# A change to a kernel

A Trainium2 kernel in raw Bass. Each change is traced through the code before it is run; then its result is given, and at the end why.

## The inputs

From the reference program:

~~~python
D_MODEL = 1024
BATCH = 1
SEQ = 256
DEPTH = 2
PLE_DIM = 256
DIFF_HEADS = 8
DIFF_HEAD_DIM = 64
DIFF_V_DIM = 2 * DIFF_HEAD_DIM
MLA_HEADS = 8
MLA_Q_RANK = 384
MLA_KV_RANK = 256
MLA_NOPE_DIM = 64
MLA_ROPE_DIM = 32
MLA_V_DIM = 64
ROPE_THETA = 10000.0
REL_BUCKETS = 32
REL_MAX_DIST = 128
DENSE_FF = 2816
N_EXPERTS = 8
TOP_K = 2
EXPERT_FF = 3584
EXPERT_BLOCK = 128
Q_BLOCK = 128
EPS = 1e-5
DEEPNORM_ALPHA = (2.0 * DEPTH) ** 0.25
DEEPNORM_BETA = (8.0 * DEPTH) ** -0.25
N_DENSE = (DEPTH + 1) // 2
N_MOE = DEPTH // 2
DIFF_Q_COLS = DIFF_HEADS * 2 * DIFF_HEAD_DIM
DIFF_K_COLS = DIFF_HEADS * 2 * DIFF_HEAD_DIM
DIFF_V_COLS = DIFF_HEADS * DIFF_V_DIM
GATE_COLS = 2 * D_MODEL
IN_SIZES = (DIFF_Q_COLS, DIFF_K_COLS, DIFF_V_COLS, MLA_Q_RANK, MLA_KV_RANK, MLA_ROPE_DIM, GATE_COLS)
IN_SPLIT_IDX = [sum(IN_SIZES[:j + 1]) for j in range(len(IN_SIZES) - 1)]
IN_COLS = sum(IN_SIZES)
D_FF = 2816
A_CHUNK = 128
A_GROUPS = 4
A_GROUP_DIM = 128
B_WINDOW = 128
C_HEADS = 4
def setup_inputs(seed=0):
    out = dict(first_inputs(seed))
    for name, value in second_inputs(seed + 1).items():
        if name != "x":
            out[name + "_2"] = value
    return out
def setup_inputs(seed=0):
    import zlib
    import numpy as np
    out = dict(_drawn_inputs(seed))
    spreads = {}
    factors = {'mla_kv_norm_g': 3.198, 'attn_sinks_2': 3.117, 'b_gate': 4.577}
    for name, (base, spread) in spreads.items():
        noise = np.random.default_rng([zlib.crc32(name.encode()), seed]).standard_normal(out[name].shape)
        drawn = base * np.exp(spread * noise) if base else spread * noise
        out[name] = __import__('jax').numpy.asarray(drawn.astype(out[name].dtype))
    for name, factor in factors.items():
        out[name] = (out[name] * factor).astype(out[name].dtype)
    return out
~~~

## The kernel

This version passes the check below. Parts that the changes do not touch are left out, as marked.

~~~python
import math
from contextlib import ExitStack
import numpy as np
import concourse.bass as bass
from concourse import mybir
F32 = mybir.dt.float32
I32 = mybir.dt.int32
U32 = mybir.dt.uint32
ALU = mybir.AluOpType
ACT = mybir.ActivationFunctionType
AX = mybir.AxisListType.X
P = 128
SEQ = 256
HALVES = SEQ // P
D = 1024
KT = D // P
LAYERS = 2
ALPHA = (2.0 * LAYERS) ** 0.25
LN_EPS, RMS_EPS = 1e-5, 1e-6
HEADS = 8
DENSE_FF, EXPERT_FF, EXPERTS = 2816, 3584, 8
Q_RANK, KV_RANK, ROPE, NOPE, MLA_V = 384, 256, 32, 64, 64
HALF_ROPE = ROPE // 2
MLA_QK = NOPE + ROPE
LATENT = Q_RANK + KV_RANK + ROPE
BUCKETS, MAX_DIST = 32, 128
MAPS1 = HEADS + HEADS // 2
MAPS2 = HEADS // 2
PAIRS1 = HEADS // 2
BIAS_JOBS = 4
BLOCK_ROWS = P // BUCKETS
GROUPS1 = P // BLOCK_ROWS
LAM_INIT = [0.8 - 0.6 * math.exp(-0.3 * i) for i in range(LAYERS)]
MAGIC = 1.5 * 2.0 ** 23
TWO_PI = (6.28125, 0.0019350051879882812, 3.019916050561733e-07)
PI_DOWN = 3.1415925
D_FF = 2816
A_GROUPS = 4
C_HEADS, C_V = 4, 256
SWA_DIM = 64
FF_STEP = 256
UNIT = 3 * KT * FF_STEP
UP = 2 * KT * FF_STEP
GEMM = KT * 512
SLOTS = 4
FFN_STEPS = DENSE_FF // FF_STEP
DOWN_UNITS = (FFN_STEPS + 1) // 2
FOLDS_AHEAD = 2 * 7
FFN_UNITS = FFN_STEPS + DOWN_UNITS
EXPERT_UNIT = 3 * KT * P
EXPERT_UP = 2 * KT * P
# ... lines 52 to 57 stand in the diff
BLOCK2 = MOE_START
LAYER2 = 2 * FFN_UNITS + MIX2
FFN2_START = BLOCK2 + FFN_UNITS + MIX2
DENSE = 0
assert DENSE_FF == D_FF and LAYER2 % SLOTS == 0 and EXPERT_UNITS % ROUND == 0 and ROUND * EXPERT_UNIT <= SLOTS * UNIT
MAP = P + 2 * P
NEG = -1e30
COLS1 = dict(b_gate=0, subln=16, q_norm=17, kv_norm=20)
COLS2 = dict(ffn1=0, mix=8, b_gate=16, v_norm=40, ret=44, ffn2=52)
N_COLS1, N_COLS2 = 22, 60
START_LOADS = 8
CAP = 5 * SEQ * 2 // EXPERTS // 4
GROUPS = 2
STRIP = P // GROUPS
def t5_thresholds():
    n = np.arange(0, 4 * MAX_DIST)
    exact = BUCKETS // 2
    ratio = np.maximum(n, 1).astype(np.float32) / np.float32(exact)
    large = exact + (np.log(ratio) / np.float32(math.log(MAX_DIST / exact)) * np.float32(BUCKETS - exact)).astype(np.int32)
    bucket = np.where(n < exact, n, np.minimum(large, BUCKETS - 1))
    return [int(np.argmax(bucket >= b)) for b in range(1, BUCKETS)]
def order(*names):
    return {name: i for i, name in enumerate(names)}
def attention_order(maps, between, name):
    out = []
    for i in range(maps + 3):
        out += [f"{name}{n}" for n in between[i]]
        if i < maps:
            out.append(f"scores{i}")
        if 0 <= i - 2 < maps:
            out.append(f"turn{i - 2}")
        if 0 <= i - 3 < maps:
            out.append(f"values{i - 3}")
    return out
def spread(*counts):
    ends = np.cumsum(counts)
    return [range(end - count, end) for end, count in zip(ends, counts)]
C_GATES = spread(0, 0, 1, 0, 1, 0, 0)
SEVENS = order("a_u", "b_q", "c_q", "c_k", "c_v0", "c_v1", "c_g0", "c_g1", "gate_a0", "gate_a1", "gate_b0", "gate_b1", "gate_c0", "gate_c1",
               "branch_c0", "branch_c1")
def ended(*names):
    return [part for name in names for part in (name, f"{name}_end")]
GATES1 = spread(1, 1, 1, 1, 1, 1, 1, 1, 1, 2, 2, 2, 1, 0, 0)
QKV_SEVENS = order("dq0", "dq1", "dk0", "dk1", "dv0", "dv1")
def halves_of(*names):
    return [part for name in names for part in (name, f"{name}_end")]
JOBS1 = [order(
# ... lines 105 to 108 left out
    "ple_proj0", "ple_proj1", "x_turn1", *last) for with_bias, last in (
# ... lines 110 to 150 left out
        self.sem, self.per = sem, per
# ... lines 152 to 158 left out
def build(nc, a, out):
    with ExitStack() as ctx:
        def sb(name, words, dtype=F32):
            return ctx.enter_context(nc.sbuf_tensor(name, [P, words], dtype))
        ring = sb("weight_ring", SLOTS * UNIT)
# ... lines 164 to 171 left out
        routing = sb("routing", HALVES * EXPERTS * 8)
# ... lines 173 to 191 left out
        extra = [ring[:, n * UNIT + GEMM:(n + 1) * UNIT] for n in range(SLOTS)]
# ... lines 193 to 214 left out
        reached = [ring[:, n * UNIT + GEMM:n * UNIT + GEMM + 4 * MAP].rearrange("p (c k) -> p c k", c=4) for n in range(2)]
        bias_rows = [ring[:, n * UNIT + GEMM:n * UNIT + GEMM + 4 * MAP].rearrange("p (r k) -> p r k", r=4) for n in range(2, 4)]
# ... lines 217 to 226 left out
        gate1 = [ring[:, n * UNIT + GEMM:(n + 1) * UNIT].rearrange("p (k t) -> p k t", k=KT) for n in range(2)]
# ... lines 228 to 231 left out
        router = view(60, KT * EXPERTS + EXPERTS + 3 * P)
# ... lines 233 to 285 left out
        slot_of, pick = (view(24 + n * 2 * EXPERTS / 256, 2 * EXPERTS, "p (h e) -> p h e", h=HALVES) for n in range(2))
        mask = routing[:, 64:80].rearrange("p (h e) -> p h e", h=HALVES)
        mask2 = routing[:, 80:96].rearrange("p (h e) -> p h e", h=HALVES)
        top_gate = routing[:, 48:64].rearrange("p (h e) -> p h e", h=HALVES)
        def new(name):
            return ctx.enter_context(nc.semaphore(name))
        loaded = [new(f"slot{i}_loaded") for i in range(SLOTS)]
        unit_used = new("unit_used")
        start_loaded = new("start_loaded")
        x_loaded = [new(f"x_part{i}_loaded") for i in range(KT // 2)]
        once = Signals(new, "once_", consts=3, setup=19, lam_sum=1, lam_exp=1, trig=2, bias=HEADS, ind=2 + 2 * GROUPS1, bias_moved=2 * BIAS_JOBS * 16,
                       tables_loaded=16, sinks=LAYERS, tops=6, top_exp=1, pick=10, masked=5, slotted=2,
                       row_loaded=16, g=2, stored=32)
        def attention(jobs):
            return dict(biased=2 * jobs, maxed=2 * jobs, negated=jobs, exped=4 * jobs, inverse=jobs,
                        weighed=4 * jobs, turned=jobs, values=jobs)
        f = Signals(new, "first_", full=len(JOBS1[0]), eps_added=7, **attention(MAPS1), lam_weight=8,
                    latent=2, latent_sq=4, latent_rs=2, latent_n=4, cqT=3, ckvT=2, q_rows=2, kv_rows=4, rope_tmp=16,
                    kcat=4, q_rot=4, qT=2, kT=2, qkv_copied=6, o_sq=4, o_rs=1, o_n=2, oT=2,
                    bias_rows=BIAS_JOBS, gate=16, sigmoid=16, m_tmp=2, mT=4, mix=2, ln_stats=8, ln_aggr=4, ln_rs=4, ln_n=4, x=4,
                    norm_rows=32, turned_x=4, ple_loaded=32, ple_rows=2, ple_sig=2, embedded=4)
        s = Signals(new, "second_", full=len(JOBS2), eps_added=9, **attention(MAPS2), sink_diff=4, sink_exp=4, sink_added=4,
                    params=32, sq=6, rs=6, n=6, turned_act=24, turned_dve=24, av=1, av_sq=2, av_rs=1, av_n=2, ws=1, uT=1,
                    ya_tmp=4, yaT=1, bkv=3, bk_moved=32, cqw=1, ckw=1, cg=1, scT=4, state=1,
                    o_stats=8, o_aggr=8, o_rs=2, o_n=8, yc=2, ycT=8, gate=24, m_tmp=4, mT=6, mix=2,
                    mix_tokens=8, mix_weights=4 * len(SEVENS), first_copied=len(SEVENS), merged=7 * len(SEVENS))
        qkv = Signals(new, "qkv_", summed=4 + 4 * len(QKV_SEVENS), merged=7 * len(QKV_SEVENS))
        moe = Signals(new, "expert_", hidden=EXPERT_UNITS, silu=EXPERT_UNITS, gated=EXPERT_UNITS, taken=4)
        expert_loaded = [new(f"expert_unit{q}_loaded") for q in range(ROUND)]
        expert_used = new("expert_unit_used")
        route = Signals(new, "route_", hot=2, turned=1, gathered=1, columns=1, copied_act=2, copied_dve=3,
                        y_turned=2, scattered=2, cleared=1)
        ffn = Signals(new, "ffn_", hidden=1, silu=2 * FFN_STEPS + 1, gated=FFN_STEPS + 1, token_sum=4, weight_sum=4 * (FFN_STEPS - 1),
                      folded=7 * (FFN_STEPS - 1), down_sum=8 * FFN_STEPS, paired=FFN_STEPS - 4, summed=7, taken=11)
        def slot(c, k_tiles, width):
            base = (c % SLOTS) * UNIT
            return ring[:, base:base + k_tiles * width].rearrange("p (k n) -> p k n", k=k_tiles)
        def landed(c, turns):
            return loaded[c % SLOTS], 16 * (c // SLOTS + 1) + 16 * turns
        def up_weights(c):
            return slot(c, 2 * KT, FF_STEP).rearrange("p (m k) n -> p m k n", m=2)
        def down_weights(c0, p):
            base = (c0 + FFN_STEPS + p // 2) % SLOTS * UNIT + p % 2 * 2 * D
            return ring[:, base:base + 2 * D].rearrange("p (i n) -> p i n", i=2)
        def up_group(u, j, m):
            at = j * SEQ + m * P
            return psum[:, 4 * (1 - u % 2) + at // 512, at % 512:at % 512 + P]
        def up_groups(u, j):
            at = j * SEQ
# ... lines 335 to 343 stand in the diff
        def early_gate():
            return banks(JOBS1[1], "rank")[:, 1]
        def banks(jobs, name):
            b = 2 * FIXED_PAIR.get(name, jobs[name] % 4)
            return psum[:, b:b + 2]
        def merged(l, name):
            return s["merged"].by(l, 7 * SEVENS[name] + 7)
        def mix_weights(name, j):
            n = SEVENS[name]
            return extra[2 * (n % 2) + j // 2][:, j % 2 * GEMM // 4:(j % 2 + 1) * GEMM // 4]
        def mix_terms(name):
            if name in ("c_g0", "c_g1"):
                return cg_terms
            return early_terms if SEVENS[name] < SEVENS["gate_a0"] else late_terms
        def qkv_merged(name):
            return qkv["merged"].by(0, 7 * QKV_SEVENS[name] + 7)
        def qkv_weights(name, j):
            n = QKV_SEVENS[name]
            return extra[2 * (n % 2) + j // 2][:, j % 2 * GEMM // 4:(j % 2 + 1) * GEMM // 4]
        block = ctx.enter_context(nc.Block())
        @block.sync
        def _(sp):
            def load(c, turns, source, words=GEMM):
                if not (isinstance(turns, int) and c + SLOTS * turns < SLOTS):
                    sp.wait_ge(unit_used, c - SLOTS + 1 + SLOTS * turns)
                base = (c % SLOTS) * UNIT
                sp.dma_start(ring[:, base:base + words], source).then_inc(loaded[c % SLOTS], 16)
            def load_ffn(name, n, c0, turns):
                for u in range(FFN_STEPS):
                    load(c0 + u, turns, a[name + "_up"][(n * FFN_STEPS + u) * P:(n * FFN_STEPS + u + 1) * P, :])
                for d in range(DOWN_UNITS):
                    words = 2 * D * min(2, FFN_STEPS - 2 * d)
                    load(c0 + FFN_STEPS + d, turns, a[name + "_down"][(n * DOWN_UNITS + d) * P:(n * DOWN_UNITS + d + 1) * P, 0:words], words)
            for i in range(KT // 2):
                for place, name, words in ((arena, "xT", 2 * SEQ), (ring, "first_wide", 2 * 512)):
                    last = i == KT // 2 - 1 and name == "first_wide"
                    sp.dma_start(place[:, i * words:(i + 1) * words], a[name][0:P, i * words:(i + 1) * words]).then_inc(loaded[0] if last else x_loaded[i], 16)
            narrow = {1: ("latent1", KT * (LATENT - 512)), 8: ("w_uq", 3 * 768), 9: ("w_ukv", 2 * D), MIX1: ("ple_proj", 2 * D)}
            c = 0
            for l in range(LAYERS):
                wide = 0
                for u in range(MIX1 + PLE):
                    if c == 0:
                        wide += 1
                    elif u in narrow:
                        name, words = narrow[u]
                        load(c, 0, a[name][l * P:(l + 1) * P, :], words)
                    else:
                        at = l * 18 + (33 - wide if l == 1 and wide >= 16 else wide)
                        load(c, 0, a["first_wide"][at * P:(at + 1) * P, :])
                        wide += 1
                    c += 1
                    if c == 2:
                        sp.wait_ge(start_loaded, 16 * START_LOADS)
                    if c == SLOTS:
                        sp.dma_start(x_rows[:], a["x_rows"][:, :]).then_inc(start_loaded, 16)
# ... lines 400 to 412 stand in the diff
                with sp.Fori(0, ROUNDS) as g:
                    load_round(e, g)
            sp.wait_ge(expert_used, EXPERTS * EXPERT_UNITS)
            for l in range(LAYERS):
                turns = l * (LAYER2 // SLOTS)
                load_ffn("ffn1", l, BLOCK2, turns)
                for view_, name in ((wsT, "spatial_w"), (bs, "spatial_b")):
                    sp.dma_start(view_, a[name][bass.ds(l * P, P), :].rearrange("p (g t) -> p g t", g=A_GROUPS)).then_inc(s["params"].sem, 16)
                wide = 0
                for u in range(MIX2):
                    c = BLOCK2 + FFN_UNITS + u
                    if u == 3:
                        load(c, turns, a["swa_kv"][bass.ds(l * P, P), :], KT * 256)
                    else:
                        load(c, turns, a["second_wide"][bass.ds((l * (MIX2 - 1) + wide) * P, P), :])
                        wide += 1
                load_ffn("ffn2", l, FFN2_START, turns)
            sp.wait_ge(*s["mix"].by(LAYERS - 1))
            sp.dma_start(last_row, a["final_norm"][:, :]).then_inc(once["row_loaded"].sem, 16)
            for h in range(HALVES):
                sp.wait_ge(*once["g"].by(0, h + 1))
                sp.dma_start(out[h * P:(h + 1) * P, :], xn[:, h]).then_inc(once["stored"].sem, 16)
            sp.wait_ge(*once["stored"].by(0))
        @block.gpsimd
        def _(pool):
            def root(sig, l, name, added, o, mean, eps):
                at = 2 * HEADS * (1 if eps == LN_EPS else 2)
                nc.gpsimd.tensor_tensor(out=o, in0=mean, in1=consts[:, at:at + o.shape[1]], op=ALU.add).then_inc(sig["eps_added"].sem, 1)
                pool.wait_ge(*sig["eps_added"].by(l, added))
                nc.gpsimd.tensor_tensor(out=o, in0=o, in1=consts[:, 0:o.shape[1]], op=ALU.pow).then_inc(sig[name].sem, 1)
            def latent_roots(l):
                for n in range(2):
                    pool.wait_ge(*f["latent_sq"].by(l, 2 * n + 2))
                    root(f, l, "latent_rs", n + 1, rs[:, 2 * n:2 * n + 2], sq[:, 2 * n:2 * n + 2], LN_EPS)
            def half_root(l, n, h, added):
                pool.wait_ge(*s["sq"].by(l, 2 * n + h + 1))
                root(s, l, "rs", added, rs[:, h:h + 1], sq[:, h:h + 1], RMS_EPS)
            def layernorm_root(l, n, h):
                pool.wait_ge(*f["ln_aggr"].by(l, 2 * n + h + 1))
                root(f, l, "ln_rs", 4 + 2 * n + h, rs[:, h:h + 1], mean_var[:, h:h + 1, 1], LN_EPS)
            for n, value in enumerate((-0.5, LN_EPS, RMS_EPS)):
                nc.gpsimd.memset(consts[:, 2 * HEADS * n:2 * HEADS * (n + 1)], value).then_inc(once["consts"].sem, 1)
            pool.wait_ge(*once["consts"].by(0))
            for l in range(LAYERS):
                latent_roots(l)
                if l == 0:
                    pool.wait_ge(*once["bias"].by(0))
# ... lines 460 to 497 left out
        def _(pe):
            open_units = [0]
            def count_unit(m):
                if open_units[0]:
                    m.then_inc(unit_used, open_units[0])
# ... lines 503 to 522 left out
            def turn_rows(jobs, name, source, tiles, first):
                for n in range(tiles):
                    for h in range(HALVES):
                        m = pe.transpose(pair(jobs, name)[:, n * SEQ + h * P:n * SEQ + (h + 1) * P],
                                         source[:, h, first + n * P:first + (n + 1) * P], ident[:])
# ... lines 528 to 544 left out
            def network(which, c0, turns, begin=None, finish=None):
                def whole_unit():
# ... lines 547 to 549 left out
                    for h in range(1 if begin is None else HALVES):
# ... lines 551 to 553 left out
                        for i in range(2):
# ... lines 555 to 561 left out
                            if h == 1 or begin is None:
                                if i == 0:
                                    mm.then_inc(ffn["hidden"].sem, 1)
                                else:
                                    mm.then_inc(unit_used, 1)
                def up_unit(u, q, t):
# ... lines 568 to 587 left out
                    mm.then_inc(unit_used, 1)
                whole_unit()
                pe.wait_ge(*ffn["token_sum"].by(which))
                with pe.Fori(0, 2) as g:
                    for q in range(1, 1 + SLOTS):
                        up_unit(SLOTS * g + q, q, turns + g)
                for u in (FFN_STEPS - 2, FFN_STEPS - 1):
                    up_unit(u, u, turns)
                def down(p, name):
                    b, first, second = down_weights(c0, p), hidden[:, 2 * p], hidden[:, 2 * p + 1]
                    t, hs = down_sum[p % 4], hidden_sum[p % 4]
                    lo, hi = slice(0, 512), slice(512, D)
                    bank, lhs, rhs = dict(
                        P1=(2, first[:, 0:P], b[:, 0, lo]), P6=(3, hs[:, 1], t[:, 1]), P2=(0, second[:, 0:P], b[:, 1, lo]),
                        P7=(1, hs[:, 2], t[:, 2]), P5=(4, hs[:, 0], t[:, 0]), P3=(5, hs[:, 3], b[:, 1, hi]),
                        P4=(7, second[:, P:SEQ], t[:, 3]))[name]
                    return pe.matmul(psum[:, bank], lhs, rhs, start=p == 0, stop=p == FFN_STEPS - 1, skip_group_check=True)
                for p in range(FFN_STEPS - 4):
                    pe.wait_ge(*landed(c0 + FFN_STEPS + p // 2, turns))
                    pe.wait_ge(*ffn["down_sum"].by(which, 8 * p + 8))
                    for name in ("P1", "P6", "P2", "P7", "P5", "P3", "P4"):
                        if p == 0 and name == "P5":
                            pe.wait_ge(*ffn["folded"].by(which, FOLDS_AHEAD + 7 * (FFN_STEPS - 1)))
                        m = down(p, name)
                        if name == "P1":
                            count_unit(m)
                    m.then_inc(ffn["paired"].sem, 1)
                    if p % 2 == 1:
                        end_unit()
                last = FFN_STEPS - 1
                for p in range(last - 3, last + 1):
                    pe.wait_ge(*landed(c0 + FFN_STEPS + p // 2, turns))
                    pe.wait_ge(*ffn["down_sum"].by(which, 8 * p + 8))
                    for name in ("P1", "P6", "P5", "P2", "P3"):
                        m = down(p, name)
                        if p == last:
                            m.then_inc(ffn["summed"].sem, 1)
                        elif name == "P1":
                            count_unit(m)
                for name in ("P7", "P4"):
                    down(last - 3, name)
                end_unit()
                for name in ("P7", "P4"):
                    for p in range(last - 2, last + 1):
                        if name == "P4" and p == last and finish is not None:
                            finish()
                        m = down(p, name)
                        if name == "P7" and p == last - 2:
                            count_unit(m)
                    m.then_inc(ffn["summed"].sem, 1)
                end_unit()
                end_unit()
            def gather(e):
                pe.wait_ge(*route["hot"].by(e))
                for k in range(KT):
                    for h in range(HALVES):
                        for g in range(GROUPS):
                            at = k * P + g * STRIP
                            mm = pe.matmul(psum[g * STRIP:(g + 1) * STRIP, 6 + k // 4, k % 4 * CAP:(k % 4 + 1) * CAP], X[:, h, at:at + STRIP],
                                           slots_hot[:, h, :], start=h == 0, stop=h == HALVES - 1)
                mm.then_inc(route["gathered"].sem, 1)
            def expert_rounds(e, up, down, ready=None):
# ... lines 650 to 656 stand in the diff
                        if q == 1:
                            pe.wait_ge(*route["cleared"].by(e))
                        if q > 0:
                            pe.wait_ge(*moe["gated"].by(e, ROUND * g + q))
                            down(q - 1).then_inc(expert_used, 1)
            def chosen_up(q):
                w = expert_unit(q)[:, 0:EXPERT_UP].rearrange("p (m k n) -> p m k n", m=2, k=KT)
                for m in range(2):
                    for k in range(KT):
                        for g in range(GROUPS):
                            mm = pe.matmul(psum[g * STRIP:(g + 1) * STRIP, q % 4, m * CAP:(m + 1) * CAP], w[:, m, k, g * STRIP:(g + 1) * STRIP],
                                           chosen[:, k, :], start=k == 0, stop=k == KT - 1)
                return mm
            def chosen_down(q):
                w = expert_unit(q)[:, EXPERT_UP:]
                for k in range(KT):
                    for g in range(GROUPS):
                        at = k * P + g * STRIP
                        mm = pe.matmul(psum[g * STRIP:(g + 1) * STRIP, 4 + k // 4, k % 4 * CAP:(k % 4 + 1) * CAP], w[:, at:at + STRIP],
                                       hT[:, q % 4, 0:CAP], start=False, stop=False, skip_group_check=True)
                return mm
            def expert_result(e):
                for h in range(HALVES):
                    m = pe.transpose(psum[0:CAP, 6 + h, 4 * CAP:4 * CAP + P], slots_hot[:, h, :], ident[:])
                m.then_inc(route["turned"].sem, 1)
                for n, copied in enumerate(("copied_act", "copied_dve")):
                    pe.wait_ge(*route[copied].by(e, 1))
                    for k in range(4):
                        m = pe.transpose(psum[0:CAP, n, k * P:(k + 1) * P], y_columns[:, 4 * n + k, :], ident[:])
                    m.then_inc(route["y_turned"].sem, 1)
                pe.wait_ge(*route["copied_act"].by(e))
                pe.wait_ge(*route["copied_dve"].by(e, 2))
                for h in range(HALVES):
                    for n in range(2):
                        if h == 0 and n == 1:
                            pe.wait_ge(*route["copied_dve"].by(e))
                        m = pe.matmul(psum[:, 2 + 2 * h + n], tokens_hot[0:CAP, h, :], expert_rows[0:CAP, n * 512:(n + 1) * 512], start=True, stop=True)
                    m.then_inc(route["scattered"].sem, 1)
            def whole_up(q):
                w = expert_unit(q)[:, 0:EXPERT_UP].rearrange("p (m k n) -> p m k n", m=2, k=KT)
                for m in range(2):
                    mm = product([(psum[:, q % 4, m * SEQ:(m + 1) * SEQ], w[:, m, k], xT[:, k, :]) for k in range(KT)])
                return mm
            def whole_down(q):
                w = expert_unit(q)[:, EXPERT_UP:]
                for h in range(HALVES):
# ... lines 703 to 710 left out
            def half_rows(jobs, name, lhs, half, first, turns, early, late, within=None, where=1):
                for part, ready in enumerate((early, late)):
                    pe.wait_ge(*ready)
                    for n in range(2):
                        pe.wait_ge(*landed(first + n, turns))
                        if part == 1 and n == where and within is not None:
                            within()
                        w = slot(first + n, KT, 512)
# ... lines 719 to 730 left out
            for l in range(LAYERS):
# ... lines 732 to 934 left out
                r, earlier, ones = (router[:, at:at + size] for at, size in (
                    (0, KT * EXPERTS), (KT * EXPERTS + EXPERTS, P), (KT * EXPERTS + EXPERTS + P, P)))
                r = r.rearrange("p (k e) -> p k e", k=KT)
                def route_tokens():
# ... lines 939 to 941 left out
                    for h in range(HALVES):
                        m = row_product(o[:, h * EXPERTS:(h + 1) * EXPERTS], r, KT, EXPERTS, xT, h)
                    m.then_inc(f["full"].sem, 1)
                def rank_tokens():
# ... lines 946 to 948 left out
                    pe.matmul(o[:, 0:EXPERTS], earlier, mask[:, 0, :], start=True, stop=True)
                    for i, (lhs, h) in enumerate(((earlier, 1), (ones, 0))):
                        pe.matmul(o[:, EXPERTS:2 * EXPERTS], lhs, mask[:, h, :], start=i == 0, stop=i == 1)
                    for h in range(HALVES):
                        m = pe.matmul(o[:, 2 * EXPERTS:3 * EXPERTS], ones, mask[:, h, :], start=h == 0, stop=h == 1)
# ... lines 954 to 965 left out
                else:
# ... lines 967 to 975 left out
                    gate_half(early_gate(), 1, slot(c + 1, KT, 512)).then_inc(unit_used, 1)
# ... lines 977 to 983 left out
                else:
                    assert c == MOE_START
# ... lines 986 to 988 left out
                    with pe.If(most <= CAP):
                        with pe.Fori(0, EXPERTS) as e:
# ... lines 991 to 993 left out
                    with pe.Else():
                        with pe.Fori(0, EXPERTS) as e:
# ... lines 996 to 998 left out
            for l in range(LAYERS):
                J = JOBS2
                turns = l * (LAYER2 // SLOTS)
# ... lines 1002 to 1182 left out
        def _(act):
# ... lines 1184 to 1189 left out
            def network_silus(which, c0, turns):
                for i in range(2):
                    if i == 0:
                        act.wait_ge(*ffn["hidden"].by(which))
                    else:
                        act.wait_ge(unit_used, c0 + 1 + SLOTS * turns)
                    nc.scalar.activation(silus[0][:, i, :], psum[:, whole_unit_bank(which) + i, 0:SEQ], ACT.Silu).then_inc(ffn["silu"].sem, 1)
                for u in range(1, FFN_STEPS):
                    act.wait_ge(unit_used, c0 + u + 1 + SLOTS * turns)
# ... lines 1199 to 1206 left out
            def expert_silus(e, tokens):
                with act.Fori(0, ROUNDS) as g:
                    for q in range(ROUND):
                        act.wait_ge(*moe["hidden"].by(e, ROUND * g + q + 1))
                        nc.scalar.activation(sil[:, q % 2, 0:tokens], psum[:, q % 4, 0:tokens], ACT.Silu).then_inc(moe["silu"].sem, 1)
            def expert_result(e):
                act.wait_ge(expert_used, EXPERT_UNITS * (e + 1))
# ... lines 1214 to 1232 left out
            for l in range(LAYERS):
# ... lines 1234 to 1321 left out
                else:
                    act.wait_ge(unit_used, MOE_START)
# ... lines 1324 to 1328 left out
                else:
                    act.wait_ge(*once["slotted"].by(0))
                    most = act.value_load(busiest[0:1, 0:1], min_val=0, max_val=SEQ)
                    with act.If(most <= CAP):
                        with act.Fori(0, EXPERTS) as e:
# ... lines 1334 to 1336 left out
                    with act.Else():
                        with act.Fori(0, EXPERTS) as e:
# ... lines 1339 to 1341 left out
            for l in range(LAYERS):
# ... lines 1343 to 1359 left out
                network_silus(2 * l + 1, BLOCK2, l * (LAYER2 // SLOTS))
# ... lines 1361 to 1428 left out
                network_silus(2 * l + 2, FFN2_START, l * (LAYER2 // SLOTS))
# ... lines 1430 to 1435 left out
        def _(dve):
# ... lines 1437 to 1452 left out
            def sum_weights(which, c0, turns, u, parts):
                w, o = up_weights(c0 + u), weight_sum[u % 2]
                low, high = (slice(kk * KT // 2, (kk + 1) * KT // 2) for kk in range(2))
                first, second = slice(0, P), slice(P, 2 * P)
                before = 4 * (u - 1)
                for part in parts:
                    if part == 0:
                        dve.wait_ge(*landed(c0 + u, turns))
                        if u > 2:
                            dve.wait_ge(unit_used, c0 + u - 1 + SLOTS * turns)
                        v.tensor_tensor(o[:, 0], w[:, :, low, second], w[:, :, high, second], ALU.add).then_inc(ffn["weight_sum"].sem, 1)
                    elif part == 1:
                        v.tensor_tensor(o[:, 2], w[:, :, low, first], w[:, :, low, second], ALU.subtract).then_inc(ffn["weight_sum"].sem, 1)
                    elif part == 2:
                        dve.wait_ge(*ffn["weight_sum"].by(which, before + 1))
                        v.tensor_tensor(o[:, 1], o[:, 0], w[:, :, low, first], ALU.subtract).then_inc(ffn["weight_sum"].sem, 1)
                    else:
                        dve.wait_ge(*ffn["weight_sum"].by(which, before + 3))
                        v.tensor_tensor(o[:, 3], w[:, :, high, first], o[:, 1], ALU.subtract).then_inc(ffn["weight_sum"].sem, 1)
            def sum_tokens(which):
                low, high = (slice(kk * KT // 2, (kk + 1) * KT // 2) for kk in range(2))
                first, second = slice(0, P), slice(P, SEQ)
                v.tensor_tensor(token_sum[:, 0], xT[:, low, second], xT[:, low, first], ALU.subtract).then_inc(ffn["token_sum"].sem, 1)
# ... lines 1476 to 1479 left out
                v.tensor_tensor(token_sum[:, 3], token_sum[:, 1], xT[:, high, first], ALU.subtract).then_inc(ffn["token_sum"].sem, 1)
# ... lines 1481 to 1503 left out
            def sum_pair(which, c0, turns, p):
                b, t, hs = down_weights(c0, p), down_sum[p % 4], hidden_sum[p % 4]
                first, second = hidden[:, 2 * p], hidden[:, 2 * p + 1]
# ... lines 1507 to 1513 left out
                v.tensor_tensor(hs[:, 0], first[:, P:SEQ], second[:, P:SEQ], ALU.add).then_inc(ffn["down_sum"].sem, 1)
                v.tensor_tensor(t[:, 2], b[:, 1, hi], b[:, 0, hi], ALU.subtract).then_inc(ffn["down_sum"].sem, 1)
                v.tensor_tensor(hs[:, 2], first[:, 0:P], first[:, P:SEQ], ALU.subtract).then_inc(ffn["down_sum"].sem, 1)
                dve.wait_ge(*ffn["down_sum"].by(which, done + 2))
                v.tensor_tensor(t[:, 1], b[:, 1, hi], t[:, 0], ALU.subtract).then_inc(ffn["down_sum"].sem, 1)
                v.tensor_tensor(hs[:, 1], hs[:, 0], first[:, 0:P], ALU.subtract).then_inc(ffn["down_sum"].sem, 1)
# ... lines 1520 to 1544 left out
            def add_half(which, h, place, scale, part=None):
                P6, P5, P2, P3, P7, P4 = (psum[:, bank] for bank in (3, 4, 0, 5, 1, 7))
                u2, u4, u3, last, p1 = (result_sum[:, j] for j in range(5))
                low, high = place[:, h, 0:512], place[:, h, 512:]
                if h == 0:
# ... lines 1550 to 1560 left out
                    v.tensor_tensor(last, u4, P3, ALU.add).then_inc(ffn["taken"].sem, 1)
                    dve.wait_ge(*ffn["taken"].by(which, 5))
                    scaled_add(high, last, scale)
                elif part != 1:
# ... lines 1565 to 1567 left out
                    v.tensor_tensor(last, u3, P5, ALU.add).then_inc(ffn["taken"].sem, 1)
                    dve.wait_ge(*ffn["taken"].by(which, 8))
                    scaled_add(high, last, scale)
# ... lines 1571 to 1575 left out
            def map_slots(slots):
                slot_number = router[:, KT * EXPERTS + EXPERTS + 2 * P:]
# ... lines 1578 to 1581 left out
            def expert_tiles(e, tokens, apart):
                with dve.Fori(0, ROUNDS) as g:
                    for q in range(ROUND):
                        dve.wait_ge(*moe["silu"].by(e, ROUND * g + q + 1))
                        v.tensor_tensor(hT[:, q % 4, 0:tokens], sil[:, q % 2, 0:tokens], psum[:, q % 4, apart:apart + tokens], ALU.mult).then_inc(moe["gated"].sem, 1)
                dve.wait_ge(expert_used, EXPERT_UNITS * (e + 1))
            def add_result(e, bank, h):
                for n in range(2):
                    part = R[:, h, 512 * n:512 * n + 512]
                    v.scalar_tensor_tensor(out=part, in0=psum[:, bank + 2 * h + n], scalar=pick[:, h, bass.ds(e, 1)],
                                           in1=part, op0=ALU.mult, op1=ALU.add).then_inc(moe["taken"].sem, 1)
            def expert_result(e, finish=None):
# ... lines 1594 to 1596 left out
                if finish is None:
                    map_slots(lambda h: slot_of[:, h, bass.ds(e + 1, 1)])
# ... lines 1599 to 1645 left out
            for l in range(LAYERS):
# ... lines 1647 to 1665 left out
                def sum_qkv_tokens():
                    low, high = (slice(kk * KT // 2, (kk + 1) * KT // 2) for kk in range(2))
                    first, second = slice(0, P), slice(P, SEQ)
                    dve.wait_ge(*f["turned_x"].by(0))
                    v.tensor_tensor(qkv_tokens[:, 0], xT[:, low, second], xT[:, low, first], ALU.subtract).then_inc(qkv["summed"].sem, 1)
# ... lines 1671 to 1674 left out
                    v.tensor_tensor(qkv_tokens[:, 3], qkv_tokens[:, 1], xT[:, high, first], ALU.subtract).then_inc(qkv["summed"].sem, 1)
# ... lines 1676 to 1695 left out
                def merge_qkv(name):
                    n, i = QKV_SEVENS[name], int(name[2])
                    start, end = (pair(J, half).rearrange("p (j n) -> p j n", j=4) for half in (name, f"{name}_end"))
                    u2, u3, u4, first = (qkv_terms[:, j] for j in range(4))
# ... lines 1700 to 1711 left out
                    v.tensor_tensor(u2, first, start[:, 2], ALU.add).then_inc(qkv["merged"].sem, 1)
                    merged_part(first, start[:, 1], 0, 0)
# ... lines 1714 to 1866 left out
                else:
                    dve.wait_ge(*f["full"].by(l, J["route"] + 1))
                    v.tensor_copy(logit, pair(J, "route")[:, 0:HALVES * EXPERTS].rearrange("p (h e) -> p h e", h=HALVES)).then_inc(once["tops"].sem, 1)
# ... lines 1870 to 1881 left out
                    iota = router[:, KT * EXPERTS:KT * EXPERTS + EXPERTS]
# ... lines 1883 to 1900 left out
                    v.scalar_tensor_tensor(out=slot_of, in0=o[:, 0:2 * EXPERTS].rearrange("p (h e) -> p h e", h=HALVES),
                                           scalar=1.0, in1=mask, op0=ALU.add, op1=ALU.mult).then_inc(once["slotted"].sem, 1)
                    v.tensor_reduce(top_gate[:, 0, 0:1], o[:, 2 * EXPERTS:3 * EXPERTS], AX, ALU.max).then_inc(once["pick"].sem, 1)
# ... lines 1904 to 1920 left out
                    with dve.If(most <= CAP):
                        with dve.Fori(0, EXPERTS - 1) as e:
# ... lines 1923 to 1926 left out
                        expert_tiles(EXPERTS - 1, CAP, CAP)
                        expert_result(EXPERTS - 1, first_half)
                    with dve.Else():
                        clear_accumulators(512, 4)
                        with dve.Fori(0, EXPERTS) as e:
# ... lines 1932 to 1945 left out
            for l in range(LAYERS):
                J = JOBS2
                turns = l * (LAYER2 // SLOTS)
# ... lines 1949 to 1973 left out
                def sum_mix_tokens(o, x, done):
                    low, high = (slice(kk * KT // 2, (kk + 1) * KT // 2) for kk in range(2))
                    first, second = slice(0, P), slice(P, SEQ)
                    v.tensor_tensor(o[:, 0], x[:, low, second], x[:, low, first], ALU.subtract).then_inc(s["mix_tokens"].sem, 1)
# ... lines 1978 to 1981 left out
                    v.tensor_tensor(o[:, 3], o[:, 1], x[:, high, first], ALU.subtract).then_inc(s["mix_tokens"].sem, 1)
# ... lines 1983 to 2001 left out
                def merge(name, place, by_rows=False):
                    n = SEVENS[name]
                    start, end = (pair(J, half).rearrange("p (j n) -> p j n", j=4) for half in (name, f"{name}_end"))
                    u2, u3, u4, first = (mix_terms(name)[:, j] for j in range(4))
# ... lines 2006 to 2015 left out
                    v.tensor_tensor(u2, first, start[:, 2], ALU.add).then_inc(s["merged"].sem, 1)
                    plus(None, first, start[:, 1], 0, 0)
# ... lines 2018 to 2167 left out
                if l + 1 < LAYERS:
                    following = (2 * l + 3, BLOCK2, turns + LAYER2 // SLOTS, 1)
# ... lines 2170 to 2187 left out
def causal_map():
    q, k = np.arange(P)[:, None], np.arange(P)[None, :]
    own = np.where(k <= q, 0.0, NEG)
    return np.concatenate([own, np.zeros((P, P)), own], axis=1).astype(np.float32)
def window_map():
    q, k = np.arange(P)[:, None], np.arange(P)[None, :]
    own = np.where(k <= q, q - k, -NEG)
    before = np.where(q + P - k < P, q + P - k, -NEG)
    return np.concatenate([own, before, own], axis=1).astype(np.float32)
# ... lines 2197 to 2205 left out
def tiles(w):
    k, n = w.shape
    return w.reshape(k // P, P, n).transpose(1, 0, 2).reshape(P, -1)
def column_blocks(w, width=512):
    return [tiles(w[:, i:i + width]) for i in range(0, w.shape[1], width)]
def network_units(w1, w3, w2, step=FF_STEP):
    out = []
    for i in range(0, w1.shape[1], step):
        out.append(np.concatenate([tiles(w1[:, i:i + step]), tiles(w3[:, i:i + step]), tiles(w2[i:i + step])], axis=1))
    return out
def network_weights(w1, w3, w2):
    ups = [np.concatenate([tiles(w1[:, i:i + FF_STEP]), tiles(w3[:, i:i + FF_STEP])], axis=1) for i in range(0, w1.shape[1], FF_STEP)]
    downs = np.zeros((DOWN_UNITS, P, 4 * D), np.float32)
    for d in range(DOWN_UNITS):
        part = tiles(w2[2 * d * FF_STEP:2 * (d + 1) * FF_STEP])
        downs[d, :, :part.shape[1]] = part
    return np.concatenate(ups), downs.reshape(-1, 4 * D)
def on_columns(vector):
    return vector.reshape(-1, P).T
def repeated(vector):
    return np.broadcast_to(np.asarray(vector).reshape(1, -1), (P, np.asarray(vector).size))
def grouped(positions):
    return np.repeat(np.asarray(positions).reshape(HALVES * GROUPS1, BLOCK_ROWS).T, BUCKETS, axis=0)
def block_rows(table):
    own, below = (np.zeros((BLOCK_ROWS, BUCKETS, BLOCK_ROWS, HEADS), np.float32) for _ in range(2))
    for q in range(BLOCK_ROWS):
        own[q, :, q] = table
        below[q, 1:, q] = table[:-1]
    reached_at = np.array([-3e38] + t5_thresholds(), np.float32)
    return np.concatenate([own.reshape(P, -1), below.reshape(P, -1), np.tile(reached_at, BLOCK_ROWS)[:, None]], axis=1)
def arrange(i):
    x = i["x"][0]
    w_in, wide, latent1, uq, ukv = i["w_in"], [], [], [], []
    qkv = 3 * D
    for l in range(LAYERS):
        w = w_in[l]
        latent_cols = w[:, qkv:qkv + LATENT]
        gate = w[:, qkv + LATENT:]
        wide += [tiles(latent_cols[:, :512])] + column_blocks(w[:, :qkv])
        latent1.append(tiles(latent_cols[:, 512:]))
        uq.append(tiles(i["w_uq"][l]))
        ukv.append(tiles(i["w_ukv"][l]))
        wide += column_blocks(gate) + [tiles(i["w_branch_mla"][l])] + column_blocks(i["w_branch_diff"][l])
        wide += column_blocks(i["w_out"][l]) + column_blocks(i["w_ple_gate"][l])
    dense_up, dense_down = network_weights(i["dense_w1"][0], i["dense_w3"][0], i["dense_w2"][0])
    a = dict(
        xT=tiles(np.ascontiguousarray(x.T)), x_rows=tiles(x),
# ... lines 2253 to 2259 stand in the diff
        router=np.concatenate([tiles(i["router_w"][0]), repeated(np.arange(EXPERTS, dtype=np.float32)),
                               np.triu(np.ones((P, P), np.float32), 1), np.ones((P, P), np.float32),
                               repeated(np.arange(1, P + 1, dtype=np.float32))], axis=1),
        lambdas=np.concatenate([repeated(i[n][l]) for l in range(LAYERS) for n in ("lambda_q1", "lambda_k1", "lambda_q2", "lambda_k2")], axis=1),
        positions=np.concatenate([repeated(i["positions"][0]), on_columns(i["positions"][0]), grouped(i["positions"][0])], axis=1),
        bias_tables=block_rows(i["rel_bias_table"]),
        inv_freq=repeated(np.float32(10000.0) ** (-np.arange(HALF_ROPE, dtype=np.float32) / np.float32(HALF_ROPE))),
        columns_first=np.concatenate([on_columns(i[n][l]) for l in range(LAYERS) for n in ("b_gate", "diff_subln_g", "mla_q_norm_g", "mla_kv_norm_g")], axis=1),
        identity=np.eye(P, dtype=np.float32), causal=causal_map())
    wide, kv = [], []
    cuts = np.cumsum([512, 512, 512, 128, 128, 512, 512, 1024, 1024, 3072])[:-1]
    for l in range(LAYERS):
        a_u, a_v, b_q, b_k, b_v, c_q, c_k, c_v, c_g, gate = np.split(i["w_in_2"][l], cuts, axis=1)
        kv.append(tiles(np.concatenate([b_k, b_v], axis=1)))
        for w in (a_v, a_u, b_q, c_q, c_k, c_v, c_g, gate[:, :D]):
            wide += column_blocks(w)
        wide += [tiles(i["w_branch_a_2"][l])] + column_blocks(gate[:, D:2 * D]) + [tiles(i["w_branch_b_2"][l])]
        wide += column_blocks(gate[:, 2 * D:]) + column_blocks(i["w_branch_c_2"][l]) + column_blocks(i["w_out_2"][l])
    decay, queries, keys = retention_tables()
    a.update(
        second_wide=np.concatenate(wide), swa_kv=np.concatenate(kv),
        spatial_w=np.concatenate([np.ascontiguousarray(w.transpose(2, 0, 1)).reshape(P, -1) for w in i["gmlp_w_s_2"]]),
        spatial_b=np.concatenate([repeated(b) for b in i["gmlp_b_s_2"]]),
        columns_second=np.concatenate([on_columns(i[n][l]) for l in range(LAYERS) for n in ("ffn1_norm_2", "mix_norm_2", "b_gate_2", "gmlp_v_norm_2", "ret_gn_2", "ffn2_norm_2")], axis=1),
        tables2=np.concatenate([decay, queries, window_map(), keys, repeated(np.repeat(i["attn_sinks_2"].reshape(-1), 2))], axis=1),
        final_norm=repeated(i["final_norm_2"]))
    for name in ("ffn1", "ffn2"):
        parts = [network_weights(i[name + "_w_in_2"][l][:, :D_FF], i[name + "_w_in_2"][l][:, D_FF:], i[name + "_w_out_2"][l]) for l in range(LAYERS)]
        a[name + "_up"], a[name + "_down"] = (np.concatenate([part[n] for part in parts]) for n in range(2))
    return {name: np.ascontiguousarray(array) for name, array in a.items()}
def kernel(**inputs):
    import concourse.bacc as bacc
    from concourse.bass_utils import run_bass_kernel_spmd
    arrays = arrange({name: np.asarray(value) for name, value in inputs.items()})
    nc = bacc.Bacc("TRN2", target_bir_lowering=False, num_devices=1)
    places = {name: nc.dram_tensor(f"in_{name}", x.shape, mybir.dt.from_np(x.dtype), kind="ExternalInput").ap() for name, x in arrays.items()}
    out = nc.dram_tensor("out", (SEQ, D), F32, kind="ExternalOutput").ap()
    build(nc, places, out)
    result = run_bass_kernel_spmd(nc, [{f"in_{name}": x for name, x in arrays.items()}], core_ids=[0])
    return result.results[0]["out"].reshape(1, SEQ, D)
~~~

## The check

Each version is built for the chip and then run in the instruction-level simulator with its race detector on. The run must end, and the outputs must be finite and agree with the reference within bounds. A version can fail by a data race, a semaphore race, a deadlock, NaN or inf, wrong values, a read of memory that it has not written, or a refusal by the build. The simulator fills memory that was never written with NaN and refuses most reads of bytes that still belong to an earlier tile.

## Change 1, to the kernel above

~~~diff
--- before.py
+++ after.py
@@ -52,6 +52,7 @@
 ROUND = 7
 EXPERT_UNITS = EXPERT_FF // P
 ROUNDS = EXPERT_UNITS // ROUND
+EXPERT_LOADS = ((0, 1), (2, 3), (4, 5), (6, 6))
 MIX1, PLE, MIX2 = 19, 3, 22
 DENSE_START = MIX1 + PLE
 MOE_START = DENSE_START + FFN_UNITS + MIX1 + PLE
@@ -335,9 +336,11 @@
             return psum[:, 4 * (1 - u % 2) + at // 512, at % 512:at % 512 + SEQ].rearrange("p (m t) -> p m t", m=2)
         def whole_unit_bank(which):
             return 4 if which == DENSE else 6
+        def expert_units(first, last):
+            at = (2 * (MOE_START % SLOTS) + first) % (2 * SLOTS) * EXPERT_UNIT
+            return ring[:, at:at + (last + 1 - first) * EXPERT_UNIT]
         def expert_unit(q):
-            at = (2 * (MOE_START % SLOTS) + q) % (2 * SLOTS) * EXPERT_UNIT
-            return ring[:, at:at + EXPERT_UNIT]
+            return expert_units(q, q)
         def pair(jobs, name):
             b = 2 * FIXED_PAIR.get(name, jobs[name] % 4)
             return psum[:, b:b + 2].rearrange("p b n -> p (b n)")
@@ -400,13 +403,14 @@
                 if l == 0:
                     load_ffn("dense", 0, c, 0)
                     c += FFN_UNITS
-            for q in range(ROUND):
-                sp.wait_ge(unit_used, MOE_START - SLOTS + 1 + q // 2)
-                sp.dma_start(expert_unit(q), a["experts"][q * P:(q + 1) * P, :]).then_inc(expert_loaded[q], 16)
+            for first, last in EXPERT_LOADS:
+                sp.wait_ge(unit_used, MOE_START - SLOTS + 1 + last // 2)
+                sp.dma_start(expert_units(first, last), a["experts"][0:P, first * EXPERT_UNIT:(last + 1) * EXPERT_UNIT]).then_inc(expert_loaded[first], 16)
             def load_round(e, g):
-                for q in range(ROUND):
-                    sp.wait_ge(expert_used, ROUND * (ROUNDS * e + g) + q - ROUND + 1)
-                    sp.dma_start(expert_unit(q), a["experts"][bass.ds((e * EXPERT_UNITS + ROUND * g + q) * P, P), :]).then_inc(expert_loaded[q], 16)
+                for first, last in EXPERT_LOADS:
+                    sp.wait_ge(expert_used, ROUND * (ROUNDS * e + g) + last - ROUND + 1)
+                    sp.dma_start(expert_units(first, last), a["experts"][bass.ds((e * ROUNDS + g) * P, P), first * EXPERT_UNIT:(last + 1) * EXPERT_UNIT]).then_inc(
+                        expert_loaded[first], 16)
             with sp.Fori(1, ROUNDS) as g:
                 load_round(0, g)
             with sp.Fori(1, EXPERTS) as e:
@@ -650,7 +654,9 @@
                 with pe.Fori(0, ROUNDS) as g:
                     for q in range(ROUND + 1):
                         if q < ROUND:
-                            pe.wait_ge(expert_loaded[q], 16 * (ROUNDS * e + g + 1))
+                            for first, last in EXPERT_LOADS:
+                                if q == first:
+                                    pe.wait_ge(expert_loaded[first], 16 * (ROUNDS * e + g + 1))
                             if q == 0 and ready is not None:
                                 pe.wait_ge(*ready.by(e))
                             up(q).then_inc(moe["hidden"].sem, 1)
@@ -2253,7 +2259,8 @@
         first_wide=np.concatenate(wide), latent1=np.concatenate(latent1), w_uq=np.concatenate(uq), w_ukv=np.concatenate(ukv),
         ple_proj=np.concatenate([tiles(w) for w in i["w_ple_proj"]]),
         dense_up=dense_up, dense_down=dense_down,
-        experts=np.concatenate([u for e in range(EXPERTS) for u in network_units(i["expert_w1"][0, e], i["expert_w3"][0, e], i["expert_w2"][0, e], P)]),
+        experts=np.concatenate([np.concatenate(units[g:g + ROUND], axis=1) for units in (
+            network_units(i["expert_w1"][0, e], i["expert_w3"][0, e], i["expert_w2"][0, e], P) for e in range(EXPERTS)) for g in range(0, EXPERT_UNITS, ROUND)]),
         pT=np.concatenate([tiles(np.ascontiguousarray(p[0].T)) for p in i["p"]]),
         ln_mix=np.concatenate([np.concatenate([repeated(i["ln_mix_g"][l]), repeated(i["ln_mix_b"][l])], axis=1) for l in range(LAYERS)]),
         ln_ffn=np.concatenate([np.concatenate([repeated(i["ln_ffn_g"][l]), repeated(i["ln_ffn_b"][l])], axis=1) for l in range(LAYERS)]),
~~~

### Trace

1. The hunks in order.
   - Constants: `EXPERT_LOADS = ((0, 1), (2, 3), (4, 5), (6, 6))` is new.
   - Views: `expert_units(first, last)` returns a run of the ring; `expert_unit(q)` becomes `expert_units(q, q)`.
   - Sync queue, first round: four DMAs instead of seven, waiting on `unit_used` and signalling `expert_loaded[first]`.
   - Sync queue, `load_round`: four DMAs per round, waiting on `expert_used`, with new row and column indices into `a["experts"]`.
   - Tensor queue, `expert_rounds`: the load wait is issued only where `q == first`.
   - Host: `experts` is packed as seven units side by side per row block.

2. Constants first. KT = 8, so UNIT = 3·8·256 = 6144 words and EXPERT_UNIT = 3·8·128 = 3072 words. EXPERT_UNITS = 3584/128 = 28 and ROUNDS = 28/7 = 4. FFN_STEPS = 11, DOWN_UNITS = 6, FFN_UNITS = 17. MOE_START = 22 + 17 + 19 + 3 = 61, and 61 % 4 = 1.

3. Can a two-unit run wrap past the end of the ring? The start is (2 + first) % 8 half slots.
   - first = 0 gives half slots 2 and 3, words 6144 to 12288.
   - first = 2 gives 4 and 5, words 12288 to 18432.
   - first = 4 gives 6 and 7, words 18432 to 24576, which is exactly the ring's end (4·6144).
   - first = 6 gives (8 % 8) = 0, words 0 to 3072, length one unit.

   For single units, q = 1 gives half slot 3 and q = 5 gives 7, the second halves of those runs. The wrap falls between 5 and 6, where the list also splits.

4. First-round waits: `sp.wait_ge(unit_used, MOE_START - SLOTS + 1 + last // 2)`. The base is 58. The values are 58, 59, 60 and 58 + 6//2 = 61. The removed line with `q // 2` gave 58, 58, 59, 59, 60, 60, 61, so each unit has the same threshold as before. The pairs are slots 1, 2 and 3, whose last units before the experts are 57, 58 and 59; counts 58, 59 and 60 say those are used. Slot 0 held unit 60, and count 61 covers it. Does a pair reach bytes of an `extra` view, such as `gate1[1]` at words 10240 to 12288, earlier than before? The old unit 1 covered words 9216 to 12288 behind the same threshold 58, so the bytes and the guard are the same.

5. Reload waits: `sp.wait_ge(expert_used, ROUND * (ROUNDS * e + g) + last - ROUND + 1)`. With r = 4e + g, the need is that unit `last` of round r − 1 is finished, which is a count of 7(r − 1) + last + 1 = 7r + last − 6.
   - r = 1: thresholds 2, 4, 6, 7.
   - r = 14 (e = 3, g = 2): 93, 95, 97, 98.
   - r = 31 (e = 7, g = 3): 212, 214, 216, 217, below the total of 224.

   Using `last` covers both units of the pair. The increment is on `down(q - 1).then_inc(expert_used, 1)`, and each unit's `up` is issued before its `down`. The Trainium skill states that matmuls start and complete in program order, and that an increment attached to the matmul fires on completion. So both units' weight reads are over when the count arrives.

6. Could waiting for the later unit of a pair deadlock? Round r's load of (0, 1) needs only `down(1)` of round r − 1, issued at q = 2 there. That point needs the earlier round's loads (0, 1) and (2, 3), already issued on the sync queue, and the activation chain through `gated`. At the round's tail, q = 7 issues `down(6)` with no load wait, so count 7r is reached before the tensor queue asks for round r's unit 0. The sync queue's waits rise 2, 4, 6, 7, in the order in which the counts arise. No cycle forms.

7. Tensor-side wait: `if q == first: pe.wait_ge(expert_loaded[first], 16 * (ROUNDS * e + g + 1))`. It is issued at q = 0, 2, 4, 6. Units 1, 3 and 5 are read with no wait of their own; each lies in the DMA whose full count the same queue awaited one trip earlier, and the queue runs its wait before the later matmuls. `down(q - 1)` reads a unit whose wait has also been passed. The pull-ahead of weight loads cannot pass the queue's own earlier wait, because the later instructions are not dispatched before it.

8. Semaphore counts. Each `expert_loaded[first]`, first in 0, 2, 4, 6, gets 16 in the first round and 16 in each of 31 reloads: 512 in all, and the last wait is 16·(28 + 3 + 1) = 512. Can two DMAs on one semaphore be in flight? The Trainium skill warns that two in-flight DMAs sharing a semaphore make an intermediate count meaningless. The reload of a pair is issued only after `expert_used` shows `down(last)` of the previous round, which follows the tensor queue's passed wait on that pair. So at most one is in flight per semaphore. Semaphores 1, 3 and 5 are still created and simply go unused. No printed line outside the changed ones waits on `expert_loaded`, and all four rounds per expert pass through `expert_rounds`.

9. Host packing. One expert's `network_units(..., P)` gives 28 arrays of 128 × (1024 + 1024 + 1024) = 128 × 3072. `units[g:g + ROUND]` for g = 0, 7, 14, 21, joined on axis 1, gives 128 × 21504. There are 8·4 = 32 of these, stacked as 4096 × 21504. The comprehension runs experts outside and groups inside, so block e·4 + round sits at rows (4e + round)·128, matching `bass.ds((e * ROUNDS + g) * P, P)`. Columns `first * EXPERT_UNIT:(last + 1) * EXPERT_UNIT` select the units in order. At e = 7, g = 3 the rows are 3968 to 4096, within bounds; the last column end is 7·3072 = 21504. The first round reads rows 0 to 128, which is block 0. Within a unit the order w1, w3, w2 is unchanged, so `w = expert_unit(q)[:, 0:EXPERT_UP]` and the part after it still mean the same.

10. Is the larger DMA legal? Destination and source are both 128 × 6144 words, or 128 × 3072 for the last. The source run per row is 24 KiB, contiguous, below the 64 KiB row that the Trainium skill names when it treats long rows, and the outer dim of 128 splits over 16 engines. Descriptor counts are far below 65,535 per engine. The source pitch is 86016 bytes, which affects speed at most. The destination steps partitions in dim 0 only, and stays in the ring by step 3. The dynamic row slice now carries a static column range, which adds only a constant offset; the largest element offset is the same tensor size as before, 88,080,384 words.

11. Names and the end of the phase. `first` and `last` are assigned in the sync body and inside `load_round` and `expert_rounds`; the earlier `last` in the sync body is consumed before the new loop. The final `sp.wait_ge(expert_used, EXPERTS * EXPERT_UNITS)` still demands 224, and 224 `down` increments occur in either branch. The later block's loads use the `loaded` semaphores, which no changed line touches.

12. Weighing: no fault was met. The riskiest new access is the pair reload over a half slot that the tensor queue may still be reading; the `last - ROUND + 1` threshold with in-order matmul completion closes it. The second is the unguarded read of units 1, 3 and 5, closed by the pair's full count at the even trip. The left-out bodies of the branches use the same round function. The forecast is that the version runs to the end with the same values.

Verdict before the run: it passes the check (chance of passing: 96 in 100).

### Result

The version passed the check. It also gave the right result on a Trainium2 chip.

## Why change 1 passed

A near version failed with a data race:

~~~text
RaceCondition: Single-core race (core 0)
WRITE(weight_ring) without proper synchronization with prior op WRITE(weight_ring) that updates slot0_loaded to 256, but this WRITE only waited on slot0_loaded >= 240. Both are SDMA packets (numbered per (queue, engine) ring, over the whole run, in the order their producers registered them): prior is packets on HWDGE queue of SP (qSPDynamicHW) engines 0,1,2,3,4,5,6,7,8,9,10,11,12,13,14,15 (#68 on engine 0); current is packets on HWDGE queue of SP (qSPDynamicHW) engines 0,1,2,3,4,5,6,7,8,9,10,11,12,13,14,15 (#69 on engine 0): same ring (engine 0), but no packet from #68 up to (not including) #6 [cut]
[cut]
~~~

From that version to this one:

~~~diff
--- before.py
+++ after.py
@@ -338,5 +338,6 @@
             return 4 if which == DENSE else 6
         def expert_units(first, last):
-            return ring[:, first * EXPERT_UNIT:(last + 1) * EXPERT_UNIT]
+            at = (2 * (MOE_START % SLOTS) + first) % (2 * SLOTS) * EXPERT_UNIT
+            return ring[:, at:at + (last + 1 - first) * EXPERT_UNIT]
         def expert_unit(q):
             return expert_units(q, q)
~~~

The place most easily broken is the first expert load over the ring: where a pair starts must match the `unit_used` count it waits for. `MOE_START` is 61 and 61 % 4 = 1, so `at = (2 * (MOE_START % SLOTS) + first) % (2 * SLOTS) * EXPERT_UNIT` puts pair (0, 1) at words 6144 to 12288, slot 1. The last unit there before the experts is 57, and the wait is for 58. Units 2 to 5 follow in slots 2 and 3 behind 59 and 60; unit 6 wraps to slot 0 behind 61, after unit 60.

The near version starts at `first * EXPERT_UNIT`, so pair (0, 1) takes words 0 to 6144, slot 0. Unit 60's load brings `slot0_loaded` to 16·(60//4 + 1) = 256; unit 56's brings it to 240. A count of 58 shows unit 56 used and says nothing of unit 60, which gives the message's 256 against 240. The two writes are likely unit 60's load and the first expert pair, #68 and #69 on one ring.

The deciding rule is on the DMA skill page: DMAs on one queue are not ordered in completion, so a completion count must stand between a DMA's write and a later DMA's read or write of the same bytes. The message applies it to two writes. The slot arithmetic comes from the code.

The trace in hindsight. The forecast was right. Steps 3 and 4 decided it: pairs begin at word 6144, do not wrap, and meet thresholds 58, 59, 60 and 61 for units 57 to 60. Step 12 ranks the reload as riskiest, while the near version broke at the first load, which step 4 had closed.

Step 10 is false in "the largest element offset is the same tensor size as before, 88,080,384 words": 4096·21504 = 88,080,384 is the size, and the largest offset is 88,080,383. Nothing hangs on it.

Steps 8, 11 and 12 rest partly on left-out branch bodies for all rounds passing through `expert_rounds`. The pass settles that doubt for the path that ran; which branch that was is not shown.

To carry over. When DMAs into a rotating ring are merged, recompute each merged run's start slot, its wrap, and the last earlier load into that slot, and check that the run's wait covers that load; a shared DMA queue does not order the two writes.
